# A change to a kernel

A Trainium2 kernel in raw Bass. Each change is traced through the code before it is run; then its result is given, and at the end why.

## The inputs

From the reference program:

~~~python
D_MODEL = 1024
BATCH = 1
SEQ = 256
DEPTH = 2
HEAD_DIM = 64
N_HEADS = D_MODEL // HEAD_DIM
N_HEADS_MOBA = N_HEADS // 2
N_HEADS_DIL = N_HEADS - N_HEADS_MOBA
D_MOBA = N_HEADS_MOBA * HEAD_DIM
D_DIL = N_HEADS_DIL * HEAD_DIM
D_FF = 4 * D_MODEL
MOBA_BLOCK = 256
MOBA_TOPK = 3
MOBA_Q_BLOCK = 32
DILATED_CONFIGS = ((128, 1), (512, 4), (2048, 16))
DIL_Q_BLOCK = 64
ROPE_THETA = 10000.0
NORM_EPS = 1e-6
NEG_INF = -1e30
kernel_name = "hymba_moba_dilated_hybrid"
_drawn_inputs = setup_inputs
def setup_inputs(seed: int = 0) -> dict:
    key = jax.random.key(seed)
    ks = jax.random.split(key, 10)
    f32 = jnp.float32
    return {
        "x": jax.random.normal(ks[0], (BATCH, SEQ, D_MODEL), f32),
        "attn_norm": 1.0 + 0.02 * jax.random.normal(ks[1], (DEPTH, D_MODEL), f32),
        "w_in": jax.random.normal(ks[2], (DEPTH, D_MODEL, 3 * D_MODEL), f32) * D_MODEL ** -0.5,
        "moba_out_norm": 1.0 + 0.02 * jax.random.normal(ks[3], (DEPTH, D_MOBA), f32),
        "dil_out_norm": 1.0 + 0.02 * jax.random.normal(ks[4], (DEPTH, D_DIL), f32),
        "w_out": jax.random.normal(ks[5], (DEPTH, D_MODEL, D_MODEL), f32) * (2 * D_MODEL) ** -0.5,
        "mlp_norm": 1.0 + 0.02 * jax.random.normal(ks[6], (DEPTH, D_MODEL), f32),
        "w_up": jax.random.normal(ks[7], (DEPTH, D_MODEL, D_FF), f32) * D_MODEL ** -0.5,
        "w_down": jax.random.normal(ks[8], (DEPTH, D_FF, D_MODEL), f32) * D_FF ** -0.5,
        "final_norm": 1.0 + 0.02 * jax.random.normal(ks[9], (D_MODEL,), f32),
    }
def setup_inputs(seed=0):
    import zlib
    import numpy as np
    out = dict(_drawn_inputs(seed))
    spreads = {}
    factors = {}
    for name, (base, spread) in spreads.items():
        noise = np.random.default_rng([zlib.crc32(name.encode()), seed]).standard_normal(out[name].shape)
        drawn = base * np.exp(spread * noise) if base else spread * noise
        out[name] = __import__('jax').numpy.asarray(drawn.astype(out[name].dtype))
    for name, factor in factors.items():
        out[name] = (out[name] * factor).astype(out[name].dtype)
    return out
~~~

## The kernel

This version passes the check below. Parts that the changes do not touch are left out, as marked.

~~~python
import math
import numpy as np
import concourse.bass as bass
from concourse import mybir
from contextlib import ExitStack
F32 = mybir.dt.float32
F32R = mybir.dt.float32r
BF16 = mybir.dt.bfloat16
ALU = mybir.AluOpType
ACT = mybir.ActivationFunctionType
P = 128
D_MODEL = 1024
SEQ = 256
DEPTH = 2
HEAD_DIM = 64
HALF = HEAD_DIM // 2
N_HEADS = D_MODEL // HEAD_DIM
SET_HEADS = N_HEADS // 2
D_SET = SET_HEADS * HEAD_DIM
D_FF = 4 * D_MODEL
SCALE = HEAD_DIM ** -0.5
DILATED_CONFIGS = ((128, 1), (512, 4), (2048, 16))
ROPE_THETA = 10000.0
NORM_EPS = 1e-6
NEG_INF = -1e30
TOK = SEQ // P
KT = D_MODEL // P
BANK = 512
CHUNK = 2048
UNIT = CHUNK // 2
# ... lines 31 to 33 left out
IN_CHUNKS = 2 * GROUPS
# ... lines 35 to 44 left out
MLP_TURNS = (UPS - 2) // 2
SPLIT_TURNS = MLP_TURNS - 1
GROUP_COLUMNS = [3, 4, 5, 0, 1, 2]
# ... lines 48 to 63 stand in the diff
    ctx = ExitStack()
    with ctx:
        def sb(name, shape, dt=F32):
            return ctx.enter_context(nc.sbuf_tensor(name, [P, *shape], dt))
        def sem(name):
            return ctx.enter_context(nc.semaphore(name))
        raw = sb("raw", [RING, CHUNK])
        w_hi = sb("w_hi", [RING, CHUNK], F32R)
        w_lo = sb("w_lo", [RING, CHUNK], F32R)
        x = sb("x", [TOK, D_MODEL])
        xt = sb("xt", [KT, 2, SEQ], F32R)
        ot_hi = sb("ot_hi", [KT, SEQ], F32R)
        ot_lo = sb("ot_lo", [KT, SEQ], F32R)
        squares = sb("squares", [TOK, D_MODEL], BF16)
        rope_a = sb("rope_a", [TOK, D_SET])
        rope_b = sb("rope_b", [TOK, D_SET])
        roped = sb("roped", [2, TOK, D_SET])
        v = sb("v", [2, TOK, D_SET])
# ... lines 82 to 90 stand in the diff
        h_lo = ot_lo[:, 0:4, :].rearrange("p (b j) t -> p b j t", b=2)
        masks = sb("masks", [2, 2 * P])
        ident = sb("ident", [P])
        final_gain = sb("final_gain", [D_MODEL])
        rope_tab = sb("rope_tab", [TOK, 3 * HALF])
        rope_r = sb("rope_r", [TOK, 3 * HALF])
        layer_gains = 2 * KT + 2 * 4
        n_gains = DEPTH * layer_gains
        gain_rows = ctx.enter_context(nc.sbuf_tensor("gain_rows", [n_gains, P], F32))
        gains_all = sb("gains_all", [n_gains + layer_gains])
        gains = sb("gains", [layer_gains])
        row_bias = sb("row_bias", [2, TOK])
        row_sum = sb("row_sum", [TOK, N_HEADS])
        row_inv = sb("row_inv", [TOK, N_HEADS])
        sums = sb("sums", [STATS, TOK])
# ... lines 106 to 116 stand in the diff
        masks_loaded = sem("masks_loaded")
        gains_loaded = sem("gains_loaded")
        rope_loaded = sem("rope_loaded")
        final_gain_loaded = sem("final_gain_loaded")
        powers_set = sem("powers_set")
# ... lines 122 to 130 left out
        weights_used = sem("weights_used")
        x_updated = sem("x_updated")
        x_mid = sem("x_mid")
        x_d_added = sem("x_d_added")
        turned = sem("turned")
        turned_hi = sem("turned_hi")
        turned_lo = sem("turned_lo")
        summed = sem("summed")
        mean_done = sem("mean_done")
# ... lines 140 to 144 left out
        v_done = sem("v_done")
        qk_turned = sem("qk_turned")
        qk_copied = sem("qk_copied")
# ... lines 148 to 158 stand in the diff
        up_summed = sem("up_summed")
        h_done = sem("h_done")
        h_hi_done = sem("h_hi_done")
# ... lines 162 to 170 left out
        up_v = w_up.rearrange("l (k p) n -> l p k n", p=P)
        down_v = w_down.rearrange("l (k p) n -> l p k n", p=P)
        def used(l, u):
# ... lines 174 to 181 stand in the diff
            values = [eng.compute_val(value) for _, value in others]
            eng.wait_ge(*constant)
            for (other, _), value in zip(others, values):
                eng.wait_ge(other, value)
        @block.sync
        def _(sp):
            sp.dma_start(x[:, :, 0:SEQ], x_v[:, :, 0:SEQ]).then_inc(x_loaded[0], 16)
            sp.dma_start(ident[:, :], ident_d).then_inc(gains_loaded, 16)
            def load(l, c, slot, src, k, after_first=False):
# ... lines 191 to 196 left out
            for l in range(DEPTH):
                cols = slice(GROUP_COLUMNS[0] * BANK, (GROUP_COLUMNS[0] + 1) * BANK)
                if l == 0:
                    sp.dma_start(x[:, :, SEQ:BANK], x_v[:, :, SEQ:BANK]).then_inc(x_loaded[1], 16)
                else:
                    wait_all(sp, (split_done, UNITS_HELD), (split_done, l * UNITS + 2))
                    sp.dma_start(raw[:, 0, 0:BANK].rearrange("p (k n) -> p k n", k=1),
                                 at(in_v[:, :, 0:1, cols], l)).then_inc(first_ready[0], 16)
                sp.dma_start(raw[:, 0, BANK:UNIT].rearrange("p (k n) -> p k n", k=1),
                             at(in_v[:, :, 1:2, cols], l)).then_inc(first_ready[1], 16)
                sp.dma_start(raw[:, 0, UNIT:CHUNK].rearrange("p (k n) -> p k n", k=2),
                             at(in_v[:, :, 2:4, cols], l)).then_inc(raw_ready[0], 16)
                if l == 0:
                    sp.dma_start(x[:, :, BANK:D_MODEL], x_v[:, :, BANK:D_MODEL]).then_inc(x_loaded[2], 16)
                for c in range(1, IN_CHUNKS):
                    cols = GROUP_COLUMNS[c // 2] * BANK
# ... lines 213 to 221 left out
                def load_up(l, c, i, slot):
                    src = up_v[bass.ds(l, 1), :, :, bass.ds(i * SEQ, SEQ)]
                    load(l, c, slot, src.rearrange("a p k n -> p (a k) n"), KT)
                def load_down(l, c, i, slot):
                    src = down_v[bass.ds(l, 1), :, bass.ds(i * 2, 2), :]
# ... lines 227 to 239 left out
            def store(t, n):
                cols = slice(n * BANK, (n + 1) * BANK)
                sp.dma_start(out_d[0][t * P:(t + 1) * P, cols], x[:, t, cols]).then_inc(out_written, 16)
# ... lines 243 to 247 left out
            store(1, 0)
            sp.wait_ge(out_written, 16 * 4)
        @block.gpsimd
# ... lines 251 to 260 stand in the diff
            def rope_sum(l, j, t):
                pool.wait_ge(rope_terms, l * 8 + 2 * j + t + 1)
                if t == 0:
# ... lines 264 to 280 stand in the diff
                                   ALU.pow).then_inc(rstd_done, 1)
        @block.scalar
        def _(act):
# ... lines 284 to 290 stand in the diff
            act.sem_inc(exp_done, 2)
            def hi(l, c, slot, half, seen=None):
                if seen is not None:
                    act.wait_ge(raw_ready[slot], seen)
                act.wait_ge(weights_used, l * UNITS + c * 2 + (half + 1))
                part = slice(half * UNIT, (half + 1) * UNIT)
                act.copy(w_hi[:, slot, part], raw[:, slot, part]).then_inc(hi_done, 1)
            def turned_to_hi(l, n, tile, dst, gain):
                act.wait_ge(turned, l * TRS + n + 1)
# ... lines 300 to 312 stand in the diff
                def x_to_hi(l, k):
                    turned_to_hi(l, TR_X + k, turned_tile(x_banks, k), xt[:, k, 0, :], k)
                act.wait_ge(weights_used, l * UNITS + 1)
# ... lines 316 to 322 left out
                    x_to_hi(l, k)
                for u in range(1, HI_AHEAD):
                    hi(l, u // 2, u // 2 % RING, u % 2, visit(l, u // 2))
# ... lines 326 to 332 stand in the diff
                        g = V_AT[s]
                        act.wait_ge(weights_used, used(l, 4 * g + 3))
                        act.wait_ge(rstd_done, l * STATS + ST_X + 1)
                        for t in range(TOK):
                            last = act.activation(v[:, V_GROUPS[g], t, :], banks[2 * (g % 2) + t][:, :],
                                                  ACT.Copy, scale=rstd[:, ST_X, t:t + 1])
                        last.then_inc(v_done, 1)
                    if s in QKT_AT:
                        n = QKT_AT[s]
                        dst = (q_t, k_t)[n // 2 % 2]
                        act.wait_ge(qk_turned, l * 8 + n + 5)
                        act.copy(dst[:, 2 * (n % 2):2 * (n % 2) + 2, :],
# ... lines 345 to 351 stand in the diff
                        h = QK_AT[s]
                        act.wait_ge(masked, l * N_HEADS + h + 1)
# ... lines 354 to 377 stand in the diff
                    act.wait_ge(h_done, l * UPS + i + 1)
                    act.wait_ge(weights_used, used(l, i * 4 + (2 * (FIRST_UP - 2) + 1)))
                    act.copy(h_hi[:, b, :, :], up_sq[:, :, :]).then_inc(h_hi_done, 1)
# ... lines 381 to 396 left out
                hi_chunk(l, CHUNKS - 1, (CHUNKS - 1) % RING, visit(l, CHUNKS - 1))
                h_to_hi(l, UPS - 1, 1, CHUNKS - 3)
# ... lines 399 to 405 stand in the diff
            for t in range(TOK):
                act.wait_ge(rstd_done, DEPTH * STATS + t + 1)
                act.wait_ge(x_gained, t + 1)
                act.activation(x[:, t, BANK:D_MODEL], rope_a[:, t, :], ACT.Copy,
                               scale=rstd[:, ST_X, t:t + 1]).then_inc(final_by_act, 1)
            act.wait_ge(final_by_act, 2)
            act.dma_start(out_d[0][P:SEQ, BANK:D_MODEL], x[:, 1, BANK:D_MODEL]).then_inc(out_written, 16)
        @block.vector
        def _(dve):
            dve.sem_inc(split_done, UNITS_HELD)
            dve.sem_inc(x_updated, 2 * TOK)
            def lo(l, c, slot, half):
                dve.wait_ge(hi_done, l * UNITS + c * 2 + (half + 1))
                part = slice(half * UNIT, (half + 1) * UNIT)
                dve.tensor_tensor(w_lo[:, slot, part], raw[:, slot, part],
                                  w_hi[:, slot, part].bitcast(F32), ALU.subtract).then_inc(split_done, 1)
            def turned_to_lo(l, n, tile, hi_t, lo_t, gain, left):
                dve.wait_ge(turned_hi, l * TRS + left + 1)
                dve.scalar_tensor_tensor(out=lo_t, in0=tile, scalar=gains[:, gain:gain + 1],
                                         in1=hi_t.bitcast(F32), op0=ALU.mult, op1=ALU.subtract)\
# ... lines 426 to 435 stand in the diff
                                         op0=ALU.mult, op1=ALU.add).then_inc(done, 1)
            def scale_rope(l):
                wait_all(dve, (rope_loaded, 16), (rstd_done, l * STATS + ST_X + 1))
                for t in range(TOK):
                    last = dve.tensor_scalar(rope_r[:, t, :], rope_tab[:, t, :],
                                             rstd[:, ST_X, t:t + 1], None, ALU.mult)
                last.then_inc(rope_scaled, 1)
            def rope_products(l, g, t):
                j = ROPE_GROUPS[g]
                dve.wait_ge(weights_used, used(l, 4 * g + 3))
# ... lines 446 to 448 left out
                bank = banks[2 * (g % 2) + t]
# ... lines 450 to 459 left out
            def first_lo(l):
                dve.wait_ge(first_hi, l + 1)
                dve.tensor_tensor(w_lo[:, 0, 0:BANK], raw[:, 0, 0:BANK], w_hi[:, 0, 0:BANK].bitcast(F32),
                                  ALU.subtract).then_inc(split_done, 1)
            dve.memset(squares[:, 1, 0:BANK], 1.0).then_inc(ones_set, 1)
            dve.wait_ge(gains_turned, 1)
            dve.tensor_copy(gains[:, :], banks[0][:, 0:layer_gains]).then_inc(gains_done, 1)
# ... lines 467 to 469 left out
            for l in range(DEPTH):
                if l == 0:
                    dve.wait_ge(gains_done, 1)
                    first_lo(l)
                    for k in range(4):
                        x_to_lo(l, TR_X, x_banks, k, 0)
# ... lines 476 to 478 left out
                for k in range(4, KT):
                    x_to_lo(l, TR_X, x_banks, k, 0)
                if l == 0:
                    lo(l, 1, 1, 0)
# ... lines 483 to 503 stand in the diff
                        wait_all(dve, (masks_loaded, 16), (scored, l * N_HEADS + h + 1),
                                 (exp_done, l * N_HEADS + h + 1))
                        bank = s_banks[h % 2]
                        dve.tensor_tensor_reduce(out=scores[:, h % 2, 0:P], in0=bank[:, 0:P], in1=m[:, P:2 * P],
                                                 scale=-SCALE, scalar=3.0e38, op0=ALU.add, op1=ALU.min,
                                                 accum_out=row_bias[:, h % 2, 0:1])
# ... lines 510 to 527 stand in the diff
                            dve.wait_ge(weights_used, used(l, 2 * IN_CHUNKS + 3))
                            dve.wait_ge(rstd_done, l * STATS + ST_D + 1)
# ... lines 530 to 535 stand in the diff
                    for t in range(TOK):
                        if (n, t) == (1, 1):
                            for k in range(3):
                                x_to_lo(l, TR_M, m_banks, k, KT)
                            dve.wait_ge(weights_used, used(l, ATT_UNITS - 1))
                        else:
                            dve.wait_ge(acc_a_done, l * 3 + 2 * n + t + 1)
                        add_to_x(acc_a[t][n], t, n, ST_A, x_mid)
                x_to_lo(l, TR_M, m_banks, 3, KT)
# ... lines 545 to 548 left out
                dve.wait_ge(turned_lo, (l + 1) * TRS)
                dve.tensor_copy(gains[:, :], gains_all[:, bass.ds((l + 1) * layer_gains, layer_gains)])\
                    .then_inc(gains_done, 1)
                def square_relu(l, i, b):
# ... lines 553 to 556 left out
                    dve.scalar_tensor_tensor(out=up_sq[:, :, :], in0=up_cross[:, :, :], scalar=0.0,
                                             in1=up_cross[:, :, :], op0=ALU.max, op1=ALU.mult).then_inc(h_done, 1)
                def h_to_lo(l, i, b):
                    dve.wait_ge(h_hi_done, l * UPS + i + 1)
                    dve.tensor_tensor(h_lo[:, b, :, :], up_sq[:, :, :],
                                      h_hi[:, b, :, :].bitcast(F32), ALU.subtract).then_inc(h_split, 1)
# ... lines 563 to 586 left out
                dve.wait_ge(rstd_done, l * STATS + ST_M + 1)
                if l + 1 < DEPTH:
                    for n in range(2):
                        for t in range(TOK):
                            if (n, t) == (1, 1):
                                for k in range(4):
                                    x_to_lo(l + 1, TR_X, x_banks, k, 0)
                                dve.wait_ge(weights_used, used(l, UNITS - 1))
                            else:
                                dve.wait_ge(acc_mlp_done, l * 3 + 2 * n + t + 1)
                            add_to_x(acc_d[t][n], t, n, ST_M, x_updated)
            def last_update(t, n):
                l = DEPTH - 1
                if (t, n) == (1, 1):
                    dve.wait_ge(weights_used, used(l, UNITS - 1))
                else:
# ... lines 603 to 609 stand in the diff
            def gain_only(t):
                dve.wait_ge(x_updated, 2 * TOK * DEPTH + 2 * t + 2)
                dve.tensor_tensor(rope_a[:, t, :], x[:, t, BANK:D_MODEL], final_gain[:, BANK:D_MODEL], ALU.mult)\
                    .then_inc(x_gained, 1)
            def gain_and_norm(t):
                dve.wait_ge(rstd_done, DEPTH * STATS + t + 1)
                dve.scalar_tensor_tensor(out=x[:, t, 0:BANK], in0=x[:, t, 0:BANK], scalar=rstd[:, ST_X, t:t + 1],
                                         in1=final_gain[:, 0:BANK], op0=ALU.mult, op1=ALU.mult)\
# ... lines 618 to 628 left out
            gain_and_norm(1)
        @block.tensor
# ... lines 631 to 639 stand in the diff
            warm_up(8)
            pe.wait_ge(gains_loaded, 32)
            pe.transpose(banks[0][:, 0:n_gains], gain_rows[:, :], ident[0:n_gains, 0:n_gains])\
                .then_inc(gains_turned, 1)
            pe.wait_ge(gains_kept, 1)
            def unit_ready(l, c, half):
                pe.wait_ge(split_done, l * UNITS + c * 2 + (half + 1 + UNITS_HELD))
            def three(out, s_hi, s_lo, m_hi, m_lo, first, last):
                pe.matmul(out, s_hi, m_hi, start=first, stop=False)
                pe.matmul(out, s_hi, m_lo, start=False, stop=False)
                return pe.matmul(out, s_lo, m_hi, start=False, stop=last)
            def turn(out, src, k):
                for t in range(TOK):
                    last = pe.transpose(out[:, t * P:(t + 1) * P], src[:, t, k * P:(k + 1) * P], ident[:, :])
                return last
# ... lines 655 to 663 stand in the diff
                c = u // 2
                cols = slice((k % 4) * BANK, (k % 4 + 1) * BANK)
                if s == 1:
                    pe.wait_ge(first_lo_half, l + 1)
                elif s % 2 == 0:
                    unit_ready(l, c, u % 2)
                if g == 0:
                    pe.wait_ge(turned_lo, l * TRS + TR_X + k + 1)
                if k == 0 and g in (2, 3, 5):
                    pe.wait_ge(rope_terms, l * 8 + 2 * ROPE_GROUPS[g - 2] + 2)
                if k == 0 and g == 4:
                    pe.wait_ge(v_done, l * 2 + 1)
                for t in range(TOK):
                    tok = slice(t * P, (t + 1) * P)
                    last = three(banks[2 * (g % 2) + t][:, :], xt[:, k, 0, tok], xt[:, k, 1, tok],
                                 w_hi[:, c % RING, cols], w_lo[:, c % RING, cols], k == 0, k == KT - 1)
                    if t == TOK - 1 and s % 2 == 1:
                        last.then_inc(weights_used, 1)
            def project_out(l, acc, k, u, t, n, first, last):
                c = u // 2
                cols = slice((u % 2) * UNIT + n * BANK, (u % 2) * UNIT + (n + 1) * BANK)
                tok = slice(t * P, (t + 1) * P)
                return three(acc[t][n][:, :], ot_hi[:, k, tok], ot_lo[:, k, tok],
                             w_hi[:, c % RING, cols], w_lo[:, c % RING, cols], first, last)
            def attention(l, s):
                if s in QKT_AT:
                    n = QKT_AT[s]
# ... lines 691 to 693 left out
                    pe.wait_ge(p_copied, l * N_HEADS + sum(x_ < s for x_ in PT_AT) + 1)
                    for k in range(2):
                        for t in range(TOK):
                            f = 2 * (n % 2) + k
# ... lines 698 to 735 stand in the diff
                    pe.matmul(s_banks[0][:, 0:P], q_t[lower, n, 0:P], k_t[lower, n, 0:P],
                              start=True, stop=True)
                    pe.matmul(s_banks[1][:, 0:P], q_t[upper, n, 0:P], k_t[upper, n, 0:P],
                              start=True, stop=True)
                    pe.matmul(s_banks[0][:, P:3 * P], q_t[lower, n, P:2 * P], k_t[lower, n, :],
# ... lines 741 to 755 stand in the diff
                cols = [slice(k * SEQ + f * P, k * SEQ + (f + 1) * P) for f in range(2)]
                for f in range(2):
                    pe.matmul(up_banks[b][:, f, :], w_hi[:, slot, cols[f]],
                              xt[:, k, :, :].rearrange("p a b -> p (a b)"), start=k == 0, stop=False)
                for f in range(2):
                    last = pe.matmul(up_banks[b][:, f, SEQ:2 * SEQ], w_lo[:, slot, cols[f]], xt[:, k, 0, :],
                                     start=False, stop=k == KT - 1)
                if k % 4 == 3:
                    last.then_inc(weights_used, 1)
# ... lines 765 to 767 left out
            def down(l, i, c, slot, b, first=False, last=False):
                pe.wait_ge(h_split, l * UPS + i + 1)
                if last:
                    unit_ready(l, c, 1)
                    for step in range(2 * TOK):
# ... lines 773 to 776 left out
                        for j in range(2):
                            cols = slice(j * UNIT + n * BANK, j * UNIT + (n + 1) * BANK)
                            tok = slice(t * P, (t + 1) * P)
                            mm = three(acc_d[t][n][:, :], h_hi[:, b, j, tok], h_lo[:, b, j, tok],
                                       w_hi[:, slot, cols], w_lo[:, slot, cols], False, j == 1)
                        if step < 2 * TOK - 1:
                            mm.then_inc(acc_mlp_done, 1)
                    mm.then_inc(weights_used, 2)
                    return
                for j in range(2):
                    unit_ready(l, c, j)
                    for t in range(TOK):
                        for n in range(2):
                            cols = slice(j * UNIT + n * BANK, j * UNIT + (n + 1) * BANK)
                            tok = slice(t * P, (t + 1) * P)
                            mm = three(acc_d[t][n][:, :], h_hi[:, b, j, tok], h_lo[:, b, j, tok],
                                       w_hi[:, slot, cols], w_lo[:, slot, cols], first and j == 0, False)
                    mm.then_inc(weights_used, 1)
            for l in range(DEPTH):
                for s in range(4 * IN_CHUNKS):
# ... lines 797 to 800 left out
                    if s == 2:
                        pe.wait_ge(x_loaded[2], 16)
                        pe.wait_ge(x_updated, l * 4 + 4)
                        pe.wait_ge(turned_lo, l * TRS + TR_X + 4)
                        turn_x(x_banks, range(4, KT))
                    project_in(l, s)
                    attention(l, s)
                pe.wait_ge(rope_terms, l * 8 + 8)
                for u in range(2 * IN_CHUNKS, 2 * IN_CHUNKS + 4, 2):
                    k0 = u - 2 * IN_CHUNKS
                    for t in range(TOK):
# ... lines 812 to 818 stand in the diff
                                mm = project_out(l, acc_d, k, u + k - k0, t, n, k == 0, k == 3)
# ... lines 820 to 854 stand in the diff
                        pe.wait_ge(turned_lo, l * TRS + TR_M + 4)
                        turn_x(m_banks, range(4, KT))
                    pe.wait_ge(turned_lo, l * TRS + TR_M + k + 1)
# ... lines 858 to 897 left out
~~~

## The check

Each version is built for the chip and then run in the instruction-level simulator with its race detector on. The run must end, and the outputs must be finite and agree with the reference within bounds. A version can fail by a data race, a semaphore race, a deadlock, NaN or inf, wrong values, a read of memory that it has not written, or a refusal by the build. The simulator fills memory that was never written with NaN and refuses most reads of bytes that still belong to an earlier tile.

## Change 1, to the kernel above

~~~diff
--- before.py
+++ after.py
@@ -48,16 +48,20 @@
 ROPE_GROUPS = {0: 0, 1: 1, 3: 2, 4: 3}
 V_GROUPS = {2: 0, 5: 1}
 QK_AT = {23 + 2 * h if h < 8 else 38 + h: h for h in range(N_HEADS)}
-PT_AT = {s + 2: h for s, h in QK_AT.items()}
-PV_AT = {s + 3: h for s, h in QK_AT.items()}
-QKT_AT = {12: 0, 13: 1, 20: 2, 21: 3, 38: 4, 40: 5, 44: 6, 47: 7}
+NORM_AT = {s + 1: h for s, h in QK_AT.items()}
+PT_AT = {s + 3: h for s, h in QK_AT.items()}
+PV_AT = {s + 4: h // 2 for s, h in QK_AT.items() if h % 2 == 1}
+EVICT_AT = {s + 1: p for s, p in PV_AT.items()}
+QKT_AT = {12: 0, 13: 1, 20: 2, 21: 3, 37: 4, 39: 5, 44: 6, 47: 7}
 ROPE_AT = {8 * g + 8: g for g in ROPE_GROUPS}
 V_AT = {8 * g + 8: g for g in V_GROUPS}
 TAIL = 56
-O_AT = {s: h // 4 for s, h in PV_AT.items() if h % 4 == 3}
-TURN_D, TURN_A = 42, 54
-X_AT = {58 + n: n for n in range(2 * TOK)}
-TR_X, TR_D, TR_A, TR_M, TRS = 0, 8, 12, 16, 24
+STAT_D = 44
+X_AT = {TAIL + n: n for n in range(2 * TOK)}
+PAIRS = N_HEADS // 2
+SET_PAIRS = PAIRS // 2
+SET_ADDS = SET_PAIRS - 1
+TR_X, TR_M, TRS = 0, KT, 2 * KT
 ST_X, ST_D, ST_A, ST_M, STATS = 0, 1, 2, 3, 4
 def hybrid_kernel(nc, x_d, w_in, w_out, w_up, w_down, final_g, gain_rows_d, ident_d, masks_d, rope_d,
                   out_d):
@@ -82,9 +86,10 @@
         q_t = sb("q_t", [4, SEQ])
         k_t = sb("k_t", [4, SEQ])
         scores = sb("scores", [2, 3 * P])
-        probs = sb("probs", [2, 3 * P])
+        probs = sb("probs", [4, 3 * P])
         probs_t = sb("probs_t", [2, 3 * P])
-        o = sb("o", [TOK, D_SET])
+        o_sq = sb("o_sq", [2, SEQ])
+        o_sum = sb("o_sum", [SEQ])
         up_cross = sb("up_cross", [2, SEQ])
         up_sq = sb("up_sq", [2, SEQ])
         h_hi = ot_hi[:, 0:4, :].rearrange("p (b j) t -> p b j t", b=2)
@@ -106,11 +111,13 @@
         means = sb("means", [STATS, TOK])
         rstd = sb("rstd", [STATS, TOK])
         powers = sb("powers", [2, TOK])
+        ones = sb("ones", [1])
         psum = ctx.enter_context(nc.psum_tensor("psum", [P, 8, BANK], F32))
         banks = [psum[:, n, :] for n in range(8)]
         s_banks, t_bank, o_bank = banks[4:6], banks[6], banks[7]
         acc_d = [[banks[2 * t + n] for n in range(2)] for t in range(TOK)]
-        acc_a = [[banks[4], banks[6]], [banks[5], banks[7]]]
+        acc_a = [[banks[4 + 2 * t + n] for n in range(2)] for t in range(TOK)]
+        stat_d, stat_a = s_banks[0][:, 3 * P:3 * P + TOK], o_bank[:, 0:TOK]
         x_banks, m_banks = banks[4:8], banks[0:4]
         up_banks = [psum[:, 4:6, :], psum[:, 6:8, :]]
         x_loaded = [sem(f"x_loaded{n}") for n in range(3)]
@@ -148,11 +155,16 @@
         scored = sem("scored")
         masked = sem("masked")
         exp_done = sem("exp_done")
+        inv_done = sem("inv_done")
+        normed = sem("normed")
         p_turned = sem("p_turned")
         p_copied = sem("p_copied")
         pv_done = sem("pv_done")
-        inv_done = sem("inv_done")
-        o_done = sem("o_done")
+        o_hi_done = sem("o_hi_done")
+        o_split = sem("o_split")
+        o_squared = sem("o_squared")
+        o_sums_added = sem("o_sums_added")
+        o_summed = sem("o_summed")
         acc_a_done = sem("acc_a_done")
         acc_mlp_done = sem("acc_mlp_done")
         cross_copied = sem("cross_copied")
@@ -174,8 +186,11 @@
             return l * UNITS + u + (1 + UNITS_HELD)
         def turned_tile(x_or_m, k):
             return x_or_m[k % 4][:, k // 4 * SEQ:(k // 4 + 1) * SEQ]
-        def pair(bank, n):
-            return bank[:, n % 2 * SEQ:(n % 2 + 1) * SEQ]
+        def o_tile(p):
+            return o_bank[:, p % 2 * SEQ:(p % 2 + 1) * SEQ]
+        def o_gain(p):
+            column = p + (2 * KT + SET_PAIRS if p < SET_PAIRS else 2 * KT - SET_PAIRS)
+            return gains[:, column:column + 1]
         def visit(l, c):
             return l * (16 * VISITS) + 16 * (c // RING + 1)
         def wait_all(eng, constant, *others):
@@ -251,10 +266,12 @@
         def _(pool):
             pool.memset(powers[:, 0, :], -0.5).then_inc(powers_set, 1)
             pool.memset(powers[:, 1, :], -1.0).then_inc(powers_set, 1)
-            def inverse_rms(l, n, width):
-                wait_all(pool, (powers_set, 2), (summed, l * STATS + n + 2))
-                pool.tensor_scalar(means[:, n, :], sums[:, n, :], 1.0 / width, NORM_EPS,
-                                   ALU.mult, ALU.add).then_inc(mean_done, 1)
+            pool.memset(ones[:, :], 1.0).then_inc(powers_set, 1)
+            def inverse_rms(l, n, width=D_MODEL):
+                if n in (ST_X, ST_M):
+                    wait_all(pool, (powers_set, 3), (summed, l * 2 + int(n == ST_M) + 2))
+                    pool.tensor_scalar(means[:, n, :], sums[:, n, :], 1.0 / width, NORM_EPS,
+                                       ALU.mult, ALU.add).then_inc(mean_done, 1)
                 pool.wait_ge(mean_done, l * STATS + n + 1)
                 pool.tensor_tensor(rstd[:, n, :], means[:, n, :], powers[:, int(n == ST_M), :],
                                    ALU.pow).then_inc(rstd_done, 1)
@@ -264,17 +281,34 @@
                     pool.wait_ge(qk_turned, l * 8 + 2 * j + 2)
                 pool.tensor_tensor(roped[:, j % 2, t, :], rope_a[:, t, :], rope_b[:, t, :], ALU.add)\
                     .then_inc(rope_done, 1)
+            def add_squares(l, p):
+                st, n = divmod(p, SET_PAIRS)
+                pool.wait_ge(o_squared, l * PAIRS + p + 1)
+                before = (l * 2 + st) * SET_ADDS + n - 1
+                if before > 0:
+                    pool.wait_ge(o_sums_added, before)
+                if n == 1 and before > 0:
+                    pool.wait_ge(o_summed, l * 2 + st)
+                pool.tensor_tensor(o_sum[:, :], o_sq[:, 0, :] if n == 1 else o_sum[:, :], o_sq[:, n % 2, :],
+                                   ALU.add).then_inc(o_sums_added, 1)
             for l in range(DEPTH):
                 pool.wait_ge(hi_done, l * UNITS + 1)
                 pool.tensor_tensor(w_lo[:, 0, BANK:UNIT], raw[:, 0, BANK:UNIT], w_hi[:, 0, BANK:UNIT].bitcast(F32),
                                    ALU.subtract).then_inc(first_lo_half, 1)
-                inverse_rms(l, ST_X, D_MODEL)
-                for j in range(4):
+                inverse_rms(l, ST_X)
+                for j in range(3):
                     for t in range(TOK):
                         rope_sum(l, j, t)
-                inverse_rms(l, ST_D, D_SET)
-                inverse_rms(l, ST_A, D_SET)
-                inverse_rms(l, ST_M, D_MODEL)
+                add_squares(l, 1)
+                add_squares(l, 2)
+                for t in range(TOK):
+                    rope_sum(l, 3, t)
+                add_squares(l, 3)
+                inverse_rms(l, ST_D)
+                for p in range(SET_PAIRS + 1, PAIRS):
+                    add_squares(l, p)
+                inverse_rms(l, ST_A)
+                inverse_rms(l, ST_M)
             for t in range(TOK):
                 pool.wait_ge(mean_done, DEPTH * STATS + t + 1)
                 pool.tensor_tensor(rstd[:, ST_X, t:t + 1], means[:, ST_X, t:t + 1], powers[:, 0, t:t + 1],
@@ -284,7 +318,7 @@
             act.dma_start(raw[:, 0, 0:BANK], w_in[0, 0:P, GROUP_COLUMNS[0] * BANK:(GROUP_COLUMNS[0] + 1) * BANK])\
                 .then_inc(first_ready[0], 16)
             act.dma_start(gain_rows[:, :], gain_rows_d).then_inc(gains_loaded, 16)
-            act.wait_ge(powers_set, 2)
+            act.wait_ge(powers_set, 3)
             act.activation(squares[:, 0, 0:TOK], powers[:, 0, :], ACT.Copy).then_inc(summed, 1)
             act.sem_inc(qk_copied, 1)
             act.sem_inc(p_copied, 1)
@@ -300,13 +334,17 @@
                 if n == TR_X:
                     act.wait_ge(gains_done, l + 1)
                 act.activation(dst, tile, ACT.Copy, scale=gains[:, gain:gain + 1]).then_inc(turned_hi, 1)
-            def pair_to_hi(l, tr, k, bank, k0, gain0):
-                for n in (k, k + 1):
-                    turned_to_hi(l, tr + n, pair(bank, n), ot_hi[:, k0 + n, :], gain0 + n)
-            def square_sums(l, n, src, width):
-                act.wait_ge(summed, l * STATS + n + 1)
+            def o_to_hi(l, p):
+                act.wait_ge(pv_done, l * N_HEADS + 2 * p + 4)
+                act.activation(ot_hi[:, p, :], o_tile(p), ACT.Copy, scale=o_gain(p)).then_inc(o_hi_done, 1)
+                added = (l * 2 + p // SET_PAIRS) * SET_ADDS + (p % SET_PAIRS // 2)
+                if added > 0:
+                    act.wait_ge(o_sums_added, added)
+                act.activation(o_sq[:, p % 2, :], o_tile(p), ACT.Square).then_inc(o_squared, 1)
+            def square_sums(l, n):
+                act.wait_ge(summed, l * 2 + int(n == ST_M) + 1)
                 for t in range(TOK):
-                    last = act.activation(squares[:, t, 0:width], src[:, t, :], ACT.Square,
+                    last = act.activation(squares[:, t, :], x[:, t, :], ACT.Square,
                                           accum_out=sums[:, n, t:t + 1])
                 last.then_inc(summed, 1)
             for l in range(DEPTH):
@@ -326,7 +364,7 @@
                     if u == (1 if l == 0 else 2):
                         for k in range(4, KT):
                             x_to_hi(l, k)
-                square_sums(l, ST_X, x, D_MODEL)
+                square_sums(l, ST_X)
                 for s in range(2 * ATT_UNITS):
                     u = s // 2 + HI_AHEAD
                     if s in V_AT:
@@ -345,7 +383,7 @@
                                  t_bank[:, :].rearrange("p (a b) -> p a b", a=2)).then_inc(qk_copied, 1)
                     if s in PT_AT:
                         h = PT_AT[s]
-                        act.wait_ge(p_turned, l * N_HEADS + h + 3)
+                        act.wait_ge(p_turned, l * N_HEADS + h + 5)
                         act.wait_ge(pv_done, l * N_HEADS + h + 1)
                         act.copy(probs_t[:, h % 2, :], t_bank[:, 0:3 * P]).then_inc(p_copied, 1)
                     if s in QK_AT:
@@ -354,24 +392,17 @@
                         act.wait_ge(p_turned, l * N_HEADS + h + 1)
                         for t in range(TOK):
                             cols = slice(0, P) if t == 0 else slice(P, 3 * P)
-                            last = act.activation(probs[:, h % 2, cols], scores[:, h % 2, cols], ACT.Exp,
+                            last = act.activation(probs[:, h % 4, cols], scores[:, h % 2, cols], ACT.Exp,
                                                   scale=-1.0, bias=row_bias[:, h % 2, t:t + 1],
                                                   accum_out=row_sum[:, t, h:h + 1])
                         last.then_inc(exp_done, 1)
-                    if s == TURN_D:
-                        for n in range(2):
-                            pair_to_hi(l, TR_D, 2 * n, s_banks[n], 0, 2 * KT + 4)
-                        square_sums(l, ST_D, o, D_SET)
-                    if s == TURN_A:
-                        pair_to_hi(l, TR_A, 0, s_banks[0], 4, 2 * KT)
-                    if s == TAIL:
-                        pair_to_hi(l, TR_A, 2, s_banks[1], 4, 2 * KT)
-                        square_sums(l, ST_A, o, D_SET)
+                    if s in EVICT_AT:
+                        o_to_hi(l, EVICT_AT[s])
                     if s % 2 == 0 and u < 2 * (FIRST_UP + 2):
                         hi(l, u // 2, u // 2 % RING, u % 2, visit(l, u // 2))
                 for k in range(KT):
                     turned_to_hi(l, TR_M + k, turned_tile(m_banks, k), xt[:, k, 0, :], KT + k)
-                square_sums(l, ST_M, x, D_MODEL)
+                square_sums(l, ST_M)
                 def h_to_hi(l, i, b, c_up):
                     act.wait_ge(weights_used, used(l, c_up * 2 + 1))
                     act.copy(up_cross[:, :, :], up_banks[b][:, :, SEQ:2 * SEQ]).then_inc(cross_copied, 1)
@@ -399,7 +430,7 @@
             for t in range(TOK):
                 for n in range(2):
                     act.wait_ge(x_updated, 2 * TOK * DEPTH + 2 * t + n + 1)
-                    act.wait_ge(summed, DEPTH * STATS + 2 * t + n + 1)
+                    act.wait_ge(summed, DEPTH * 2 + 2 * t + n + 1)
                     act.activation(squares[:, t, n * BANK:(n + 1) * BANK],
                                    x[:, t, n * BANK:(n + 1) * BANK], ACT.Square,
                                    scale=D_MODEL ** -0.5, accum_out=sums[:, n, t:t + 1]).then_inc(summed, 1)
@@ -426,10 +457,23 @@
                     .then_inc(turned_lo, 1)
             def x_to_lo(l, tr, tiles, k, gain0):
                 turned_to_lo(l, tr + k, turned_tile(tiles, k), xt[:, k, 0, :], xt[:, k, 1, :], gain0 + k, tr + k)
-            def pair_to_lo(l, tr, k, bank, k0, gain0):
-                for n in (k, k + 1):
-                    turned_to_lo(l, tr + n, pair(bank, n), ot_hi[:, k0 + n, :], ot_lo[:, k0 + n, :], gain0 + n,
-                                 tr + k + 1)
+            def o_to_lo(l, p):
+                dve.wait_ge(o_hi_done, l * PAIRS + p + 1)
+                dve.scalar_tensor_tensor(out=ot_lo[:, p, :], in0=o_tile(p), scalar=o_gain(p),
+                                         in1=ot_hi[:, p, :].bitcast(F32), op0=ALU.mult, op1=ALU.subtract)\
+                    .then_inc(o_split, 1)
+            def o_mean(l, n, stat):
+                dve.wait_ge(o_summed, l * 2 + int(n == ST_A) + 1)
+                dve.tensor_scalar(means[:, n, :], stat, 1.0 / D_SET, NORM_EPS, ALU.mult, ALU.add)\
+                    .then_inc(mean_done, 1)
+            def norm(l, h):
+                dve.wait_ge(exp_done, l * N_HEADS + h + 3)
+                dve.reciprocal(row_inv[:, :, h:h + 1], row_sum[:, :, h:h + 1]).then_inc(inv_done, 1)
+                dve.wait_ge(inv_done, l * N_HEADS + h + 1)
+                for t in range(TOK):
+                    part = probs[:, h % 4, 0:P] if t == 0 else probs[:, h % 4, P:3 * P]
+                    last = dve.tensor_scalar(part, part, row_inv[:, t, h:h + 1], None, ALU.mult)
+                last.then_inc(normed, 1)
             def add_to_x(bank, t, n, stat, done):
                 part = x[:, t, n * BANK:(n + 1) * BANK]
                 dve.scalar_tensor_tensor(out=part, in0=bank[:, :], scalar=rstd[:, stat, t:t + 1], in1=part,
@@ -483,21 +527,6 @@
                 lo(l, 1, 1, 1)
                 for s in range(2 * ATT_UNITS):
                     u = s // 2 + LO_AHEAD
-                    if s in O_AT:
-                        four = O_AT[s]
-                        heads = slice(4 * four, 4 * four + 4)
-                        dve.wait_ge(pv_done, l * N_HEADS + 4 * four + 4 + 2)
-                        dve.reciprocal(row_inv[:, :, heads], row_sum[:, :, heads]).then_inc(inv_done, 1)
-                        dve.wait_ge(inv_done, l * 4 + four + 1)
-                        if four == 2:
-                            dve.wait_ge(summed, l * STATS + ST_D + 2)
-                        cols = four % 2 * 4 * HEAD_DIM
-                        for t in range(TOK):
-                            last = dve.tensor_tensor(
-                                o[:, t, cols:cols + 4 * HEAD_DIM].rearrange("p (h d) -> p h d", h=4),
-                                o_bank[:, t * 4 * HEAD_DIM:(t + 1) * 4 * HEAD_DIM].rearrange("p (h d) -> p h d", h=4),
-                                row_inv[:, t, heads].unsqueeze(2).broadcast_to([P, 4, HEAD_DIM]), ALU.mult)
-                        last.then_inc(o_done, 1)
                     if s in QK_AT:
                         h = QK_AT[s]
                         m = masks[:, h // SET_HEADS, :]
@@ -510,18 +539,17 @@
                         dve.tensor_tensor_reduce(out=scores[:, h % 2, P:3 * P], in0=bank[:, P:3 * P], in1=m,
                                                  scale=-SCALE, scalar=3.0e38, op0=ALU.add, op1=ALU.min,
                                                  accum_out=row_bias[:, h % 2, 1:2]).then_inc(masked, 1)
+                    if s in NORM_AT:
+                        norm(l, NORM_AT[s])
                     if s in ROPE_AT:
                         if ROPE_GROUPS[ROPE_AT[s]] == 0:
                             scale_rope(l)
                         for t in range(TOK):
                             rope_products(l, ROPE_AT[s], t)
-                    if s == TURN_D:
-                        for n in range(2):
-                            pair_to_lo(l, TR_D, 2 * n, s_banks[n], 0, 2 * KT + 4)
-                    if s == TURN_A:
-                        pair_to_lo(l, TR_A, 0, s_banks[0], 4, 2 * KT)
-                    if s == TAIL:
-                        pair_to_lo(l, TR_A, 2, s_banks[1], 4, 2 * KT)
+                    if s in EVICT_AT:
+                        o_to_lo(l, EVICT_AT[s])
+                    if s == STAT_D + 1:
+                        o_mean(l, ST_D, stat_d)
                     if s in X_AT:
                         n, t = divmod(X_AT[s], TOK)
                         if X_AT[s] == 0:
@@ -530,6 +558,7 @@
                         add_to_x(acc_d[t][n], t, n, ST_D, x_d_added)
                     if s % 2 == 1 and u < 2 * FIRST_UP + 1:
                         lo(l, u // 2, u // 2 % RING, u % 2)
+                o_mean(l, ST_A, stat_a)
                 dve.wait_ge(rstd_done, l * STATS + ST_A + 1)
                 dve.wait_ge(x_d_added, l * 4 + 4)
                 for n in range(2):
@@ -603,7 +632,7 @@
                     dve.wait_ge(acc_mlp_done, l * 3 + 2 * t + n + 1)
                 add_to_x(acc_d[t][n], t, n, ST_M, x_updated)
             def final_mean(t):
-                dve.wait_ge(summed, DEPTH * STATS + 2 * t + 3)
+                dve.wait_ge(summed, DEPTH * 2 + 2 * t + 3)
                 dve.scalar_tensor_tensor(out=means[:, ST_X, t:t + 1], in0=sums[:, 0, t:t + 1], scalar=NORM_EPS,
                                          in1=sums[:, 1, t:t + 1], op0=ALU.add, op1=ALU.add)\
                     .then_inc(mean_done, 1)
@@ -631,9 +660,10 @@
         def _(pe):
             pe.sem_inc(weights_used, UNITS_HELD)
             pe.sem_inc(qk_turned, 4)
-            pe.sem_inc(p_turned, 2)
+            pe.sem_inc(p_turned, 4)
             pe.sem_inc(pv_done, 2)
             pe.wait_ge(ones_set, 1)
+            pe.wait_ge(powers_set, 3)
             def warm_up(n):
                 for _ in range(n):
                     pe.matmul(banks[1][:, :], squares[:, 1, 0:P], squares[:, 1, 0:BANK], start=True, stop=True)
@@ -655,9 +685,6 @@
             def turn_x(tiles, ks):
                 for k in ks:
                     turn(turned_tile(tiles, k), x, k).then_inc(turned, 1)
-            def turn_pair(bank, k):
-                turn(pair(bank, k), o, k)
-                turn(pair(bank, k + 1), o, k + 1).then_inc(turned, 2)
             def project_in(l, s):
                 u = s // 2
                 g, k = u // 4, u % 4 * 2 + s % 2
@@ -698,38 +725,38 @@
                             last = pe.transpose(t_bank[:, k * SEQ + t * P:k * SEQ + (t + 1) * P],
                                                 roped[:, j % 2, t, f * P:(f + 1) * P], ident[:, :])
                     last.then_inc(qk_turned, 1)
+                if s in PV_AT:
+                    p = PV_AT[s]
+                    st = p // SET_PAIRS
+                    pe.wait_ge(p_copied, l * N_HEADS + 2 * p + 3)
+                    pe.wait_ge(v_done, l * 2 + st + 1)
+                    if p >= 2:
+                        pe.wait_ge(o_squared, l * PAIRS + p - 1)
+                        pe.wait_ge(o_split, l * PAIRS + p - 1)
+                    rows = [slice(e * HEAD_DIM, (e + 1) * HEAD_DIM) for e in range(2)]
+                    heads = [slice((2 * p + e) % SET_HEADS * HEAD_DIM, ((2 * p + e) % SET_HEADS + 1) * HEAD_DIM)
+                             for e in range(2)]
+                    for e in range(2):
+                        pe.matmul(o_tile(p)[rows[e], :], v[:, st, 0, heads[e]], probs_t[:, e, 0:SEQ],
+                                  start=True, stop=False)
+                    for e in range(2):
+                        pe.matmul(o_tile(p)[rows[e], P:SEQ], v[:, st, 1, heads[e]], probs_t[:, e, SEQ:3 * P],
+                                  start=False, stop=True).then_inc(pv_done, 1)
                 if s in PT_AT:
                     h = PT_AT[s]
-                    pe.wait_ge(exp_done, l * N_HEADS + h + 3)
+                    pe.wait_ge(normed, l * N_HEADS + h + 1)
                     pe.wait_ge(p_copied, l * N_HEADS + h + 1)
                     pe.wait_ge(qk_copied, l * 8 + sum(x_ <= s for x_ in QKT_AT) + 1)
                     for n in range(3):
-                        last = pe.transpose(t_bank[:, n * P:(n + 1) * P], probs[:, h % 2, n * P:(n + 1) * P],
+                        last = pe.transpose(t_bank[:, n * P:(n + 1) * P], probs[:, h % 4, n * P:(n + 1) * P],
                                             ident[:, :])
                     last.then_inc(p_turned, 1)
-                if s in PV_AT:
-                    h = PV_AT[s]
-                    st, hh = h // SET_HEADS, h % SET_HEADS
-                    pe.wait_ge(p_copied, l * N_HEADS + h + 2)
-                    pe.wait_ge(v_done, l * 2 + st + 1)
-                    if h % 4 == 0 and h > 0:
-                        pe.wait_ge(o_done, l * 4 + h // 4)
-                    cols = slice(hh * HEAD_DIM, (hh + 1) * HEAD_DIM)
-                    pt = probs_t[:, h % 2, :]
-                    o0 = o_bank[:, h % 4 * HEAD_DIM:(h % 4 + 1) * HEAD_DIM]
-                    o1 = o_bank[:, (4 + h % 4) * HEAD_DIM:(5 + h % 4) * HEAD_DIM]
-                    pe.matmul(o0, pt[:, 0:P], v[:, st, 0, cols], start=True, stop=True)
-                    pe.matmul(o1, pt[:, P:2 * P], v[:, st, 0, cols], start=True, stop=False)
-                    pe.matmul(o1, pt[:, 2 * P:3 * P], v[:, st, 1, cols], start=False, stop=True)\
-                        .then_inc(pv_done, 1)
                 if s in QK_AT and QK_AT[s] % 2 == 0:
                     h = QK_AT[s]
                     hh = h % SET_HEADS
                     if hh % 4 == 0:
                         pe.wait_ge(qk_copied, l * 8 + 4 * (h // SET_HEADS) + hh // 4 + 4)
-                    if h == SET_HEADS:
-                        pe.wait_ge(turned_lo, l * TRS + TR_D + 4)
-                    if hh >= 2:
+                    if h >= 2:
                         pe.wait_ge(masked, l * N_HEADS + h)
                     lower, upper = slice(0, HEAD_DIM), slice(HEAD_DIM, P)
                     n = hh // 2
@@ -741,15 +768,14 @@
                               start=True, stop=True).then_inc(scored, 1)
                     pe.matmul(s_banks[1][:, P:3 * P], q_t[upper, n, P:2 * P], k_t[upper, n, :],
                               start=True, stop=True).then_inc(scored, 1)
-                if s == TURN_D:
-                    pe.wait_ge(o_done, l * 4 + 2)
-                    pe.wait_ge(masked, l * N_HEADS + SET_HEADS)
-                    for n in range(2):
-                        turn_pair(s_banks[n], 2 * n)
-                if s == TURN_A:
-                    pe.wait_ge(o_done, l * 4 + 3)
-                    pe.wait_ge(masked, l * N_HEADS + N_HEADS)
-                    turn_pair(s_banks[0], 0)
+                if s == STAT_D:
+                    sum_squares(l, 0, stat_d)
+            def sum_squares(l, st, stat):
+                pe.wait_ge(o_sums_added, (l * 2 + st + 1) * SET_ADDS)
+                for t in range(TOK):
+                    last = pe.matmul(stat[:, t:t + 1], o_sum[:, t * P:(t + 1) * P], ones[:, :],
+                                     start=True, stop=True)
+                last.then_inc(o_summed, 1)
             def up_row(l, c, slot, b, k):
                 if k % 4 == 0:
                     unit_ready(l, c, k // 4)
@@ -812,7 +838,7 @@
                         for k in range(k0, k0 + 2):
                             if t == 0:
                                 unit_ready(l, u // 2, k - k0)
-                                pe.wait_ge(turned_lo, l * TRS + TR_D + k + 1)
+                                pe.wait_ge(o_split, l * PAIRS + k + 1)
                             elif k == 0:
                                 pe.wait_ge(v_done, l * 2 + 2)
                             for n in range(2):
@@ -820,35 +846,28 @@
                             if t == TOK - 1:
                                 mm.then_inc(weights_used, 1)
                             attention(l, 2 * u + 2 * t + k - k0)
-                attention(l, TAIL)
                 u0 = 2 * IN_CHUNKS + 4
-                unit_ready(l, u0 // 2, 1)
-                pe.wait_ge(turned_lo, l * TRS + TR_A + 2)
+                pe.wait_ge(masked, l * N_HEADS + N_HEADS)
+                for k in range(3):
+                    unit_ready(l, (u0 + k) // 2, k % 2)
+                    pe.wait_ge(o_split, l * PAIRS + SET_PAIRS + k + 1)
+                    for n in range(2):
+                        project_out(l, acc_a, 4 + k, u0 + k, 0, n, k == 0, False)
+                    attention(l, TAIL + k)
                 pe.wait_ge(p_copied, l * N_HEADS + N_HEADS + 1)
-                for n in range(2):
-                    for k in range(2):
-                        project_out(l, acc_a, 4 + k, u0 + k, 0, n, k == 0, False)
-                    if n == 0:
-                        pe.wait_ge(o_done, l * 4 + 4)
-                        turn_pair(s_banks[1], 2)
-                for n in (1, 0):
-                    if n == 0:
-                        pe.wait_ge(turned_lo, l * TRS + TR_A + 4)
-                    for k in range(2):
-                        mm = project_out(l, acc_a, 4 + k, u0 + k, 1, n, k == 0, False)
-                        if n == 0:
-                            mm.then_inc(weights_used, 1)
+                for k in range(3):
+                    project_out(l, acc_a, 4 + k, u0 + k, 1, 0, k == 0, False)
                 unit_ready(l, u0 // 2 + 1, 1)
-                for n in range(2):
-                    for t in range(TOK):
-                        if (n, t) == (1, 1):
-                            pe.wait_ge(x_mid, l * 4 + 2)
-                            turn_x(m_banks, range(4))
-                        for k in range(2, 4):
-                            mm = project_out(l, acc_a, 4 + k, u0 + k, t, n, False, k == 3)
-                        if (n, t) != (1, 1):
-                            mm.then_inc(acc_a_done, 1)
-                mm.then_inc(weights_used, 2)
+                pe.wait_ge(o_split, l * PAIRS + PAIRS)
+                sum_squares(l, 1, stat_a)
+                for t, n in ((0, 0), (1, 0), (0, 1)):
+                    project_out(l, acc_a, 7, u0 + 3, t, n, False, True).then_inc(acc_a_done, 1)
+                pe.wait_ge(mean_done, l * STATS + ST_A + 1)
+                for k in range(4):
+                    if k == 2:
+                        pe.wait_ge(x_mid, l * 4 + 2)
+                        turn_x(m_banks, range(4))
+                    project_out(l, acc_a, 4 + k, u0 + k, 1, 1, k == 0, k == 3).then_inc(weights_used, 1)
                 for k in range(KT):
                     if k == 2:
                         pe.wait_ge(x_mid, l * 4 + 4)
~~~

### Trace

1. Diff, in order.
   - Schedule tables: QK at 23,25..37 and 46..53; norm +1; PT +3; PV per pair at 29,33,37,41,51,53,55,57; evict +1; QKT 37 and 39; STAT_D 44; X_AT 56..59.
   - Helpers: `pair` becomes `o_tile`/`o_gain`.
   - Buffers: `probs` gets 4 slots; `o` goes; `o_sq`, `o_sum`, `ones` are new.
   - PSUM: `acc_a` becomes banks 4,5 / 6,7; `stat_d` is bank 4 columns 384:386; `stat_a` is bank 7 columns 0:2.
   - Semaphores: `normed`, `o_hi_done`, `o_split`, `o_squared`, `o_sums_added`, `o_summed` are added; `o_done` goes.
   - GpSimd: `ones` memset, `add_squares`.
   - ScalarE: `o_to_hi` copies and squares from bank 7; `probs` index is h%4; `summed` is renumbered to 2 per layer.
   - VectorE: `o_to_lo`, `o_mean`, `norm`; the O_AT block is removed.
   - TensorE: PV is transposed and per pair; `sum_squares` added; the tail projection is reordered.

2. PV operands. `pe.matmul(o_tile(p)[rows[e], :], v[:, st, 0, heads[e]], probs_t[:, e, 0:SEQ]` has K=128, M=64, N=256, with outputs at partitions 0 or 64. The second matmul adds into columns 128:256. `start` clears bits per bank and quadrant. The e=1 start touches quadrants 2 and 3 only, so e=0 keeps its bits. The other tile in the bank is already complete, so its cleared bits cost nothing. Values are right.

3. `probs_t` reuse. The copy for h waits `pv_done` >= h+1, with 2 preset. For h=2 it needs 3, one increment, the finish of e=0 in pair 0, which last read slot 0. For h=3 it needs 4, both. For h=15 it needs 16: 14 increments, pairs 0..6. Closed.

4. `probs` slots. `exp` waits `p_turned` >= h+1, with 4 preset. h=4 needs 5, head 0 turned, the previous user of slot 0. The `norm` write is followed by `pe.wait_ge(normed, l * N_HEADS + h + 1)`. `row_inv` has its own wait on `inv_done`. Closed.

5. `o_sq` and `o_sum`. Pair 2 writes slot 0 after `added` = 1, the first add. Pair 4 needs 3, all adds of the first set. The first add of a set waits for the previous `o_summed`, so TensorE has read `o_sum`. `ones` is written before `pe.wait_ge(powers_set, 3)`. Closed.

6. Gains. Pair 0 uses column 2*KT+4, the old dilated gain; pair 4 uses 2*KT, the old MoBA one. The division by the row sum now sits in `norm`. Both products and the mean over 512 columns agree with the old algebra.

7. Deadlock? At 44 TensorE needs three adds. They need `o_squared` 4 (ScalarE step 42) and `rope_sum` 3 (VectorE step 40), and each needs only earlier steps. At 57 PV 7 needs PT 15 from step 56, and evict 7 is at 58. In the tail, the units 28..31 are released only at the end. Whether `hi`/`lo` at steps 58..63 need one depends on RING, HI_AHEAD and FIRST_UP, which are left out; nothing printed shows a cycle.

8. Space. `probs` adds 3 KiB, `o_sq` 2 KiB and `o_sum` 1 KiB; `o` gives back 4 KiB. Growth is about 2 KiB, and RING is not printed, so no total is formed.

9. Can two engines be in bank 7 together? ScalarE runs
   `act.activation(ot_hi[:, p, :], o_tile(p), ...).then_inc(o_hi_done, 1)` and then
   `act.activation(o_sq[:, p % 2, :], o_tile(p), ACT.Square).then_inc(o_squared, 1)`.
   VectorE's `o_to_lo` waits only `dve.wait_ge(o_hi_done, l * PAIRS + p + 1)` and then reads `in0=o_tile(p)`. For p=0 in layer 0, `o_hi_done`=1 releases VectorE exactly when ScalarE proceeds to Square. For p=0 `added` is 0, so not even a wait sits between. Both read bank 7, all four quadrants, 256 columns each. The Trainium skill's PSUM page says that ScalarE and VectorE on the same bank and quadrant collide, read against read included. No line orders Square with `o_to_lo`. The removed `pair_to_lo` waited for both `hi` reads of the bank through `tr + k + 1`; that wait has gone.

10. TensorE write against a reader of the other half? PV p waits `o_squared` and `o_split` at p-1, which covers pairs through p-2 only.
    - Middle trip, p=1: PV at 33 needs the copy of head 3 (ScalarE 32), after evict 0 at 30. ScalarE's `exp` of head 4 at 31 waits a mask that VectorE issues after its step 30, so `o_to_lo(0)` is ordered indirectly.
    - p=5: PV at 53 needs `p_copied` 13, the copy of head 11 at ScalarE step 52. In that step PT stands before `if s in EVICT_AT: o_to_hi`, so the copy precedes the reads of pair 4. The `o_squared` wait is 4, pairs 0..3. TensorE may write columns 256:512 of bank 7 while ScalarE reads columns 0:256, and VectorE likewise. Nothing orders them.

11. Bank 4. `o_mean(l, ST_D, stat_d)` at VectorE step 45 reads bank 4. TensorE's QK of head 8 at 46 waits `masked` 8, met by step 37, and `qk_copied`. Neither waits for that read. The columns differ, the bank does not: a third unordered pair.

12. Bank 7 at the end. `sum_squares(l, 1, stat_a)` follows all `o_split` and all adds, and the acc write into bank 7 follows `mean_done`. Bank 6 follows the last `p_copied`, and banks 4 and 5 the last `masked`. These close.

13. Weighing. The arithmetic and the counts hold. Step 9 comes first, at pair 0 of layer 0, and on every schedule leaves two engines unordered on one PSUM bank; steps 10 and 11 add a TensorE write against readers. The forecast is a PSUM bank conflict reported as a data race. The remaining doubt is whether the detector counts accesses to distinct columns, or two reads, as a conflict.

Verdict before the run: it fails with a data race (chance of passing: 30 in 100).

### Result

The version failed with a data race.

~~~text
PsumBankConflict: PSUM bank conflict (core 0): DVE READ(psum) and the earlier Activation READ(psum) both use PSUM bank 7, partitions 0-31, and nothing orders them: the earlier instruction is Activation instruction #54 and engine DVE is only synchronized with Activation instructions through #53.
Prior Instruction I-591 : ACT Activation out=[dt.float32@o_sq_set:[[512, 128], [1, 256]]] in=[dt.float32@psum_set+3584:[[4096, 128], [1, 256]], 0, 1, 0] func=ActivationFunctionType.Square  update:S[o_squared]++1
Current Instruction I-1562 : DVE TensorScalarPtr wait:S[o_hi_done]>=1 out=[dt.float32r@ot_lo_set:[[2048, 128], [1, 256]]] in=[dt.float32@psum_set+3584:[[4096, 128], [1, 256]], dt.float32@gains_set+20:[[24, 128], [1, 1]], dt.float32@ot_hi_set:[[2048, 128], [1, 256]]] op0=AluOpType.mult reverse0=False op1=AluOpType.subtract reverse1=False apply_transpose=False is_tensor_scalar_addr=False is_scalar_tensor_tensor=True is_tensor_tensor_scan=False negate_second_output=False  update:S[o_split]++1
~~~

## Trying a fix

Step 9 found it: Activation #54 is the `o_squared` Square of pair 0, and DVE's `S[o_hi_done]>=1` covers #53 only. `o_to_lo` must wait for that Square. The same slip in steps 10 and 11 needs PV to wait for pair p-1, and head 8's scores for `o_mean`.

~~~diff
--- before.py
+++ after.py
@@ -460,4 +460,5 @@
             def o_to_lo(l, p):
                 dve.wait_ge(o_hi_done, l * PAIRS + p + 1)
+                dve.wait_ge(o_squared, l * PAIRS + p + 1)
                 dve.scalar_tensor_tensor(out=ot_lo[:, p, :], in0=o_tile(p), scalar=o_gain(p),
                                          in1=ot_hi[:, p, :].bitcast(F32), op0=ALU.mult, op1=ALU.subtract)\
@@ -731,7 +732,7 @@
                     pe.wait_ge(p_copied, l * N_HEADS + 2 * p + 3)
                     pe.wait_ge(v_done, l * 2 + st + 1)
-                    if p >= 2:
-                        pe.wait_ge(o_squared, l * PAIRS + p - 1)
-                        pe.wait_ge(o_split, l * PAIRS + p - 1)
+                    if p >= 1:
+                        pe.wait_ge(o_squared, l * PAIRS + p)
+                        pe.wait_ge(o_split, l * PAIRS + p)
                     rows = [slice(e * HEAD_DIM, (e + 1) * HEAD_DIM) for e in range(2)]
                     heads = [slice((2 * p + e) % SET_HEADS * HEAD_DIM, ((2 * p + e) % SET_HEADS + 1) * HEAD_DIM)
@@ -757,4 +758,6 @@
                     if hh % 4 == 0:
                         pe.wait_ge(qk_copied, l * 8 + 4 * (h // SET_HEADS) + hh // 4 + 4)
+                    if h == SET_HEADS:
+                        pe.wait_ge(mean_done, l * STATS + ST_D + 1)
                     if h >= 2:
                         pe.wait_ge(masked, l * N_HEADS + h)
~~~

Bank 7 now passes from PV to the copy, the Square, `o_to_lo` and only then the next PV; bank 4 passes from the statistic through `o_mean` to head 8. Each PV from pair 1 on waits for an eviction at an earlier step, and TensorE step 46 for VectorE step 45, so no printed cycle appears. The risks are a cycle through the left-out weight-ring constants, the space total, and another fault that the early stop hid. Chance of passing: 77 in 100.

The patched version passed the check.

The run confirms the cause and finds no further fault; the patched version was not run on a chip. The patch cures the fault, giving up the overlap of `o_to_lo` with the Square and, where nothing ordered them before (as for p=5), of a PV with the previous pair's readers. "`o_to_lo` must wait for that Square" is too strong: the Square could wait for `o_split` instead. Neither the changed PV waits nor the bank 4 wait was tested alone.

## Why change 1 failed

The deciding rule is that two engines' accesses to one bank and quadrant must be ordered, reads included; the message applies it and the Trainium skill's PSUM page states it. Before the change, `pair_to_lo` waited through `tr + k + 1` for both ScalarE reads of its bank.

A chip would be harmed: the Copy's completion releases VectorE just as the Square runs, and the same page reports colliding ScalarE and VectorE reads raising `PSUM_COLLISION` and mostly returning wrong data.

The trace in hindsight. Step 9 decided it, with the right pair, bank and semaphore value. The result settles step 13's doubt about reads: the detector does count two reads as a conflict. Whether it also flags distinct columns is not shown by this message.

The overlaps of steps 10 and 11 were not reached by the failing run. The patched version has neither: PV of pair p waits until `o_split` counts pair p-1, so that pair is fully read, and head 8's scores wait for `mean_done`, which follows the bank 4 read. Step 7's tail and step 8's total rested on left-out constants, and both steps said so; the patched version's pass shows that neither stops it.

To carry over. When one engine reads a PSUM tile twice and a second engine is released to read it too, check that each of the first engine's reads is ordered before or after the second engine's read, since reads of one bank and quadrant by two engines also collide. Either the increment that the second engine waits for covers the last of those reads, or a later read of the first engine waits for the second engine.
